# A change to a kernel

A Trainium2 kernel in raw Bass for eight cores. Each change is traced through the code before it is run; then its result is given, and at the end why.

## The inputs

From the reference program:

~~~python
D_MODEL = 1024
BATCH = 4
SEQ = 8192
DEPTH = 1
MIX_WIDTH = D_MODEL
POOL_WIDTH = MIX_WIDTH // 2
POOL_WINDOWS = (2, 4, 8, 16)
N_POOL_GROUPS = len(POOL_WINDOWS)
POOL_GROUP_DIM = POOL_WIDTH // N_POOL_GROUPS
ATTN_WIDTH = MIX_WIDTH - POOL_WIDTH
HEAD_DIM = 64
N_HEADS = ATTN_WIDTH // HEAD_DIM
DILATED_PATTERNS = ((128, 1), (512, 4), (2048, 16))
BLOCK = 128
N_BUCKETS = 32
MAX_DISTANCE = 2048
D_FF = 4 * D_MODEL
NORM_EPS = 1e-6
NEG_INF = -1e30
def setup_inputs(seed: int = 0) -> dict:
    key = jax.random.key(seed)
    ks = jax.random.split(key, 12)
    f32 = jnp.float32
    nrm = lambda k, shape, scale: jax.random.normal(k, shape, f32) * scale
    return {
        "x": nrm(ks[0], (BATCH, SEQ, D_MODEL), 1.0),
        "mix_norm_g": 1.0 + nrm(ks[1], (D_MODEL,), 0.02),
        "w_in": nrm(ks[2], (D_MODEL, POOL_WIDTH + 3 * ATTN_WIDTH), D_MODEL ** -0.5),
        "pool_w": nrm(ks[3], (N_POOL_GROUPS, POOL_GROUP_DIM, POOL_GROUP_DIM), POOL_GROUP_DIM ** -0.5),
        "pool_scale": 1.0 + nrm(ks[4], (POOL_WIDTH,), 0.02),
        "q_norm_g": 1.0 + nrm(ks[5], (HEAD_DIM,), 0.02),
        "k_norm_g": 1.0 + nrm(ks[6], (HEAD_DIM,), 0.02),
        "rel_bias": nrm(ks[7], (N_BUCKETS, N_HEADS), 0.1),
        "w_out": nrm(ks[8], (MIX_WIDTH, D_MODEL), MIX_WIDTH ** -0.5),
        "mlp_norm_g": 1.0 + nrm(ks[9], (D_MODEL,), 0.02),
        "w_up": nrm(ks[10], (D_MODEL, D_FF), D_MODEL ** -0.5),
        "w_down": nrm(ks[11], (D_FF, D_MODEL), D_FF ** -0.5),
    }
~~~

## The kernel

This version passes the check below. Parts that the changes do not touch are left out, as marked.

~~~python
import math
import numpy as np
import concourse.bass as bass
import concourse.mybir as mybir
from concourse.bass_utils import run_bass_kernel_spmd
F32 = mybir.dt.float32
BF16 = mybir.dt.bfloat16
ALU = mybir.AluOpType
AF = mybir.ActivationFunctionType
NCORES = 8
D = 1024
SEQ = 8192
NOWN = 4096
CH = 2048
NCTX = 3 * CH
NBLK = NCTX // 512
DFF = 4096
EPS = 1e-6
NEG = -30000.0
DILS = (1, 4, 16)
POOLW = (2, 4, 8, 16)
NW = 14
def _bucket(n):
    if n < 16:
        return n
    d_f = np.float32(max(n, 1))
    val = np.log(d_f / np.float32(16)) / np.float32(math.log(2048 / 16)) * np.float32(16)
    return min(16 + int(np.int32(val)), 31)
# ... lines 29 to 44 left out
def _host_consts(half):
    oh, mk = _bias_consts()
    invc = np.zeros((128, 64), np.float32)
    for g, w in enumerate(POOLW):
        for r in range(4):
            for il in range(4):
                invc[:, g * 16 + r * 4 + il] = 1.0 / (min(4 * il + r + 1, w) if half == 0 else w)
    hv = np.full((128, 64), 1.0 if half == 1 else 0.0, np.float32)
    return dict(c_oh=oh, c_mk=mk, c_id=np.eye(128, dtype=np.float32), c_invc=invc, c_hv=hv)
class Plan:
    def __init__(self):
        self.steps = []
        self.total = {}
        self.n = {}
        self.banks = list(range(8))
        self.zs = []
        self.ev_end = {}
        self.open = set()
    def count(self, name):
        i = self.n.get(name, 0)
        self.n[name] = i + 1
        return i
    def bump(self, sem, by=1):
        v = self.total.get(sem, 0)
        self.total[sem] = v + by
        return v
    def bank(self, b=None):
        if b is None:
            b = next(x for x in self.banks if x not in self.open)
        self.banks.remove(b)
        self.banks.append(b)
        return b, self.bump("mb%d" % b)
    def add(self, kind, **k):
        k["kind"] = kind
        self.steps.append(k)
        return k
    def join(self, names):
        self.steps.append(dict(kind="JOIN", totals={n: self.total[n] for n in names if n in self.total}))
def x_load(P, b):
    if b:
        P.bump("x_ld%d" % (b % 3), 32)
    P.add("XL", b=b, free_mm=P.n.get("mm_end%d" % (b - 3), 0))
def x_square(P, b, s, eng):
    P.add("XQ", b=b, s=s, eng=eng, n=P.bump("x_sq_" + eng))
def x_sum(P, b, sq):
    bank, use = P.bank()
    P.bump("x_on")
    P.bump("x_rs")
    P.add("XO", b=b, bank=bank, use=use, sq=sq, free=P.ev_end.get(b - 2))
def x_column(P, b):
    P.bump("x_dg")
    P.bump("x_rt")
    P.add("XT", b=b)
def w_load(P, what):
    P.add("WL", what=what, mm=P.total.get("mm", 0))
def w_fold(P, what, kts):
    for kt in kts:
        P.add("WF", what=what, kt=kt, n=P.bump("ws_" + what))
def proj_group(P, pend, b, what, e):
    own = b >= 4
    bank, use = P.bank(e if b == 0 and what == "k" else None)
    mm = P.bump("mm")
    k = dict(b=b, what=what, e=e, bank=bank, use=use, mm=mm)
    P.ev_end[b] = (bank, use)
    if what in ("q", "k"):
        k.update(z=P.count("z"), zn=P.bump("z_mul_" + what), raw_free=P.zs[-4] if len(P.zs) >= 4 else None)
        P.zs.append((what, k["zn"]))
    elif what == "u":
        if own and e == 0:
            P.bump("u_carry")
    P.add("G", **k)
    if what in ("q", "k"):
        pend.append([1, lambda: square_qk(P, k)])
        pend.append([3, lambda: finish_qk(P, k)])
    elif what == "v" and e == 3:
        P.bump("vst", 16)
        uses = [(s["bank"], s["use"]) for s in P.steps if s["kind"] == "G" and s["b"] == b and s["what"] == "v"]
        P.add("VS", b=b, uses=uses)
    elif what == "u" and e == 3 and own:
        uses = [(s["bank"], s["use"]) for s in P.steps if s["kind"] == "G" and s["b"] == b and s["what"] == "u"]
        pend.append([1, lambda: window_a(P, b, 0, uses)])
        pend.append([2, lambda: window_b(P, b, 0, 0)])
        pend.append([2, lambda: window_b(P, b, 0, 1)])
        for g in range(2):
            pend.append([3 + g, lambda g=g: pool_out(P, b, g)])
            pend.append([4 + g, lambda g=g: pool_mix(P, b, g)])
        pend.append([4, lambda: window_a(P, b, 1, uses)])
        for o in range(4):
            pend.append([5 + o, lambda o=o: window_b(P, b, 1, o)])
        for g in range(2, 4):
            pend.append([7 + g, lambda g=g: pool_out(P, b, g)])
            pend.append([8 + g, lambda g=g: pool_mix(P, b, g)])
def square_qk(P, k):
    P.bump("z_sq")
    P.add("ZQ", z=k["z"], bank=k["bank"], use=k["use"])
def finish_qk(P, k):
    z = k["z"]
    bank, use = P.bank()
    P.bump("k_bones")
    P.bump("k_rs")
    P.bump("zst%d" % (z % 5), 16)
    P.add("ZB", z=z, zn=k["zn"], bank=bank, use=use, what=k["what"], e=k["e"], b=k["b"], rs_free=P.zs[z - 2] if z >= 2 else None)
def window_a(P, b, half, uses):
    P.add("WA", b=b, half=half, uses=uses, at=P.bump("w_a", 2), free_wb=P.total.get("w_b", 0), free_up=P.total.get("u_pool", 0))
def window_b(P, b, half, o):
    P.add("WB", b=b, half=half, o=o, at=P.bump("w_b"), w_a=P.total["w_a"], free_up=P.total.get("u_pool", 0))
def pool_out(P, b, g):
    edge = b == 4
    k = dict(b=b, g=g, edge=edge, i=P.bump("u_pool"), w_a=P.total["w_a"], w_b=P.total["w_b"])
    if edge:
        k["edge_n"] = P.bump("u_edge", 2)
    P.add("UP", **k)
def pool_mix(P, b, g):
    bank, use = P.bank()
    i = P.bump("u_mm")
    P.bump("ust%d" % (i % 2), 16)
    P.add("UM", b=b, g=g, i=i, bank=bank, use=use)
def tick(pend):
    for d in pend:
        d[0] -= 1
    while True:
        due = [d for d in pend if d[0] <= 0]
        if not due:
            return
        d = due[0]
        pend.remove(d)
        d[1]()
OWN_ORDER = "u0 q0 u1 u2 q1 u3 v0 q2 v1 q3 v2 k0 v3 k1 k2 k3".split()
HALO_ORDER = "k0 v0 k1 v1 k2 v2 k3 v3".split()
LAST_ORDER = "q0 k0 v0 q1 k1 v1 q2 k2 v2 q3 k3 v3 u0 u1 u2 u3".split()
FIRST_ORDER = "k0 k1 k2 k3 v0 v1 v2 v3".split()
def block_thunks(P, pend, b, sq_next):
    order = LAST_ORDER if b >= 10 else OWN_ORDER if b >= 4 else (["u0", "u1", "u2", "u3"] if b == 3 else []) + (HALO_ORDER if b else FIRST_ORDER)
    n = len(order)
    at = {}
    def put(frac, f):
        at.setdefault(min(n - 1, int(n * frac)), []).append(f)
    if b + 2 < NBLK and b:
        put(0, lambda: x_load(P, b + 2))
    if b == 0:
        put(0.4, lambda: w_fold(P, "v", range(8)))
    if b in (1, 2):
        what = "uq"[b - 1]
        put(0, lambda: w_load(P, what))
        for s in range(4):
            put(0.55 + 0.12 * s, lambda s=s: w_fold(P, what, (2 * s, 2 * s + 1)))
    if b + 1 < NBLK:
        for s in range(4):
            put(0.25 + 0.1 * s, lambda s=s: x_square(P, b + 1, s, sq_next))
        put(0.75, lambda: x_sum(P, b + 1, sq_next))
        put(0.9, lambda: x_column(P, b + 1))
    def thunk(i):
        proj_group(P, pend, b, order[i][0], int(order[i][1]))
        for f in at.get(i, ()):
            f()
        tick(pend)
        if i == n - 1:
            P.n["mm_end%d" % b] = P.total["mm"]
    return [lambda i=i: thunk(i) for i in range(n)]
def table_first(P):
    uses = [P.bank() for _ in range(3)]
    P.bump("f_mm", 3)
    P.bump("fd_st", 16)
    P.add("TF", uses=uses)
def table_load(P, pw):
    P.bump("hk_ld%d" % pw, 16)
    P.add("TH", pw=pw)
def table_exp(P, pw, hg):
    P.bump("t_exp")
    P.add("TM", pw=pw, hg=hg)
def convert(P):
    i = P.count("conv")
    P.bump("conv_o" if i < 2 else "conv_u" if i < 10 else "conv_d%d" % (i - 10), 16)
    P.add("CONV", i=i)
def unit_list():
    units = [(2, -1, [(2 * i, 0), (2 * i + 1, 0)]) for i in range(8)]
    for g in range(4):
        units += [(0, g, [(0, 4 * g), (0, 4 * g + 1)]), (0, g, [(0, 4 * g + 2), (0, 4 * g + 3)])]
        units += [(1, g, [(0, g), (1, g)]), (1, g, [(2, g), (3, g)])]
    return units
UNITS = unit_list()
def pair_loads(P, c, j):
    pi = (c - 1) * 4 + j
    kl_free = (pi - 1) * 48 if pi >= 2 else 0
    out = [(kl_free, "KL", dict(c=c, j=j, slot=pi % 2, use=pi // 2, free=kl_free))]
    for hh in range(2):
        H = 2 * pi + hh
        fr = 24 * (H - 1) if pi else 0
        out.append((fr, "QL", dict(c=c, j=j, hh=hh, free=fr)))
    first = (pi - 1) * 48 + 24
    out.append((first + 8 if pi else 0, "VL2", dict(c=c, j=j, use=pi, free=first + 8 if pi else 0)))
    for g in range(-1, 4):
        fr = first + 8 + 4 * (min(g + 1, 3) + 1)
        out.append((fr if pi else 0, "VL1", dict(c=c, j=j, g=g, use=pi, free=fr if pi else 0)))
    return out
def emit_load(P, kind, k):
    if kind == "KL":
        P.bump("kl%d" % k["slot"], 16)
        k["stores"] = {n: P.total[n] for n in ("zst0", "zst1", "zst2", "zst3", "zst4")}
    elif kind == "QL":
        P.bump("ql%d" % k["hh"], 16)
        k["stores"] = {n: P.total[n] for n in ("zst0", "zst1", "zst2", "zst3", "zst4")}
    elif kind == "VL2":
        P.bump("vl2", 32)
        k["stores"] = {"vst": P.total["vst"]}
    else:
        P.bump("vl1_%d" % (k["g"] + 1), 32)
        k["stores"] = {"vst": P.total["vst"]}
    P.add(kind, **k)
PROJ_SEMS = ("x_ld0 x_ld1 x_ld2 x_sq_act x_sq_pool x_on x_rs x_dg x_rt mm u_carry u_pool u_edge u_mm ust0 ust1 w_a w_b "
             "z_sq k_bones k_rs z_mul_q z_mul_k zst0 zst1 zst2 zst3 zst4 vst").split()
def attention(P, pend, loads, fill, conv_at):
    n = 2 * 8 * 24
    fill = list(fill)
    for idx in range(0, n + 2, 2):
        for i in ((idx, idx + 1) if idx < n else ()):
            H, s = i // 24, i % 24
            p, g, blocks = UNITS[s]
            c, j, hh = 1 + H // 8, (H % 8) // 2, H % 2
            bank = 2 + i % 2
            use = P.bump("mb%d" % bank)
            P.bump("sc")
            P.bump("p_mul")
            P.add("S", c=c, i=i, H=H, s=s, p=p, blocks=blocks, j=j, hh=hh, bank=bank, use=use)
        while fill and fill[0][0] <= idx + 1:
            fill.pop(0)[1]()
        if idx in conv_at:
            convert(P)
        tick(pend)
        tick(pend)
        for i in ((idx - 2, idx - 1) if idx >= 2 else ()):
            H, s = i // 24, i % 24
            p, g, blocks = UNITS[s]
            c, j, hh = 1 + H // 8, (H % 8) // 2, H % 2
            P.bump("pv")
            P.add("PV", c=c, i=i, H=H, s=s, p=p, blocks=blocks, j=j, hh=hh,
                  sums=None if i else [P.total["mb%d" % b] for b in range(4, 8)])
            if s >= 8 and s % 4 == 3:
                on = P.bump("o_ln")
                P.bump("o_cp")
                P.add("ON", H=H, hh=hh, g=g, i=i, on=on, pair=H // 2)
                if hh:
                    def ex(H=H, j=j, c=c, g=g, on=on):
                        y = P.bump("o_ex")
                        P.bump("y_mul")
                        P.bump("yst%d" % (y % 2), 16)
                        P.add("OY", pair=H // 2, j=j, c=c, g=g, y=y, on=on)
                    pend.append([2, ex])
            for ld in [x for x in loads if x[0] <= i + 1 and (x[2]["c"] == 1 or P.n.get("kv_end"))]:
                loads.remove(ld)
                emit_load(P, ld[1], ld[2])
    while pend:
        tick(pend)
    assert not fill
def spread(fill, start, end):
    return [(start + int((end - start) * i / len(fill)), f) for i, f in enumerate(fill)]
def mlp_items():
    items = [("o", 0, m, 0) for m in range(8)] + [("n", 0, 0, 0)] + [("-", 0, 0, 0)] * 8
    for B in range(8):
        items += [("u", B, f, 0) for f in range(32)]
        for gi in range(32):
            items.append(("d", B, gi // 4, gi % 4))
            if B < 7:
                if gi < 16 and gi % 2 == 0:
                    items.append(("o", B + 1, gi // 2, 0))
                if gi == 20:
                    items.append(("n", B + 1, 0, 0))
    return items
ITEMS = mlp_items()
TILES = [it for it in ITEMS if it[0] in "oud"]
TILE_AT = {it: w for w, it in enumerate(TILES)}
def load_weight(P):
    w = P.count("lw")
    if w < len(TILES):
        P.bump("wr%d" % (w % NW), 16)
        P.add("LW", wt=w, tile=TILES[w])
def first_weights(P):
    for _ in range(NW):
        load_weight(P)
def load_mix(P, B):
    P.bump("mix_ld", 16)
    P.add("LM", B=B, stores={n: P.total[n] for n in ("ust0", "ust1", "yst0", "yst1")},
          free=TILE_AT[("o", B - 1, 7, 0)] + 1 if B else 0)
def load_resid(P, B):
    P.bump("xr_ld%d" % (B % 2), 16)
    P.add("XR", B=B)
def mlp_item(P, it):
    what, B, m, q = it
    if what == "-":
        return
    if what == "n":
        bank, use = P.bank()
        P.bump("c_on")
        P.bump("c_rs")
        P.bump("c_nm", 8)
        P.add("CN", B=B, bank=bank, use=use)
        return
    w = TILE_AT[it]
    P.bump("wc")
    if what == "o":
        bank, use = P.bank()
        P.bump("c_sq")
        P.add("CO", B=B, m=m, wt=w, bank=bank, use=use, ct_free=TILE_AT[("u", B - 1, 31, 0)] + 1 if B else 0)
    elif what == "u":
        bank, use = P.bank()
        P.bump("ff")
        P.add("CU", B=B, f=m, wt=w, u=P.count("u"), bank=bank, use=use, ff_free=TILE_AT[("d", B - 1, 7, 3)] + 1 if B else 0)
        if B < 7 and m == 4:
            load_resid(P, B + 1)
        if B < 7 and m == 28:
            load_mix(P, B + 1)
    else:
        if q == 0:
            P.d_bank = P.bank()
            P.open.add(P.d_bank[0])
        bank, use = P.d_bank
        if q == 3:
            P.open.discard(bank)
            P.banks.remove(bank)
            P.banks.append(bank)
            P.bump("st%d" % ((B % 2) * 8 + m), 16)
        P.add("CD", B=B, m=m, q=q, wt=w, bank=bank, use=use)
    load_weight(P)
def make_plan():
    P = Plan()
    pend = []
# ... lines 371 to 376 left out
    P.add("GJ")
    P.banks = [4, 5, 6, 7, 0, 1, 2, 3]
    x_sum(P, 0, "act")
    x_column(P, 0)
    for b in range(4):
        for i, t in enumerate(block_thunks(P, pend, b, "act")):
            t()
            if b == 3 and i == 8:
                table_first(P)
    tab = [lambda pw=pw: table_load(P, pw) for pw in range(6)]
    tab += [lambda pw=pw, hg=hg: table_exp(P, pw, hg) for pw in range(6) for hg in range(2)]
    for b in range(4, 8):
        for i, t in enumerate(block_thunks(P, pend, b, "act" if b < 7 else "pool")):
            t()
            if tab and i % 3 == 1:
                tab.pop(0)()
            if i == 12 and b in (5, 7):
                convert(P)
    for t in tab:
        t()
    while pend:
        tick(pend)
    loads = [ld for c in (1, 2) for j in range(4) for ld in pair_loads(P, c, j)]
    for ld in [x for x in loads if x[0] == 0]:
        loads.remove(ld)
        emit_load(P, ld[1], ld[2])
    P.banks = [b for b in P.banks if b < 2]
    def kv_end():
        P.n["kv_end"] = 1
    def joined():
        P.join(PROJ_SEMS)
        first_weights(P)
        load_resid(P, 0)
    proj = [t for b in range(8, 12) for t in block_thunks(P, pend, b, "pool")]
    for t in proj[:16]:
        t()
    items = [lambda it=it: mlp_item(P, it) for it in ITEMS]
    cut = ITEMS.index(("u", 3, 20, 0))
    fill = spread(proj[16:], 0, 180)
    fill += [(172, kv_end), (192, joined), (194, lambda: load_mix(P, 0))] + spread(items[:cut], 198, 386)
    fill.sort(key=lambda x: x[0])
    attention(P, pend, loads, fill, tuple(range(6, 150, 18)) + tuple(range(152, 232, 10)))
    P.banks += [2, 3]
    for t in items[cut:]:
        t()
    return P
def build():
    nc = bass.Bass("TRN2", target_bir_lowering=False)
    def din(name, shape, dt=F32):
        return nc.dram_tensor(name, list(shape), dt, kind="ExternalInput").ap()
    xT = din("xT", [NBLK, 128, 8 * 512])
# ... lines 428 to 443 left out
    out = nc.dram_tensor("out", [8, 8, 128, 512], F32, kind="ExternalOutput").ap()
    wo_bf = nc.dram_tensor("wo_bf", [2, 128, 4096], BF16).ap()
    wup_bf = nc.dram_tensor("wup_bf", [8, 128, 4096], BF16).ap()
    wdn_bf = nc.dram_tensor("wdn_bf", [8, 128, 4096], BF16).ap()
    fd = nc.dram_tensor("fd", [8, 1536], F32).ap()
    ksc = nc.dram_tensor("ksc", [4, 128, NCTX], BF16).ap()
    qsc = nc.dram_tensor("qsc", [4, 128, NOWN], BF16).ap()
    vsc = nc.dram_tensor("vsc", [4, NCTX, 192], BF16).ap()
    mixs = nc.dram_tensor("mixs", [8, 128, NOWN], BF16).ap()
    def sb(name, shape, dt):
        return nc.alloc_sbuf_tensor(name, list(shape), dt)
    ARENA = 210432
    arena = sb("arena", [128, ARENA // 2], BF16)
# ... lines 457 to 461 left out
    ps = nc.alloc_psum_tensor("ps", [128, 8 * 512], F32)
    def bank(i):
        return ps[:, i * 512:(i + 1) * 512]
    class Carver:
        def __init__(self, at=0):
            self.at = at
        def take(self, nbytes, dt=BF16):
            a = arena[:, self.at // 2:(self.at + nbytes) // 2]
            self.at += nbytes
            assert self.at <= ARENA, self.at
            return a if dt == BF16 else a.bitcast(F32)
    invc = small[:, 0:64]
    pscale = small[:, 64:68]
# ... lines 475 to 483 left out
    A = Carver()
    winv = A.take(32768).rearrange("p (u k e) -> p u k e", u=4, k=8)
    aT = [A.take(8192).rearrange("p (k t) -> p k t", k=8) for _ in range(3)]
    xsq = A.take(8192).rearrange("p (k t) -> p k t", k=8)
    rstd = [A.take(2048, F32) for _ in range(2)]
    raw = [A.take(2048, F32) for _ in range(4)]
    sq = [A.take(1024) for _ in range(3)]
    rsqk = [A.take(2048, F32) for _ in range(2)]
    zs = [A.take(1024) for _ in range(5)]
    diag = A.take(2048, F32).rearrange("p (e t) -> p e t", e=4)
    identf = A.take(512, F32)
    vs = A.take(6144).rearrange("p (j r d) -> p j r d", j=4, r=4)
    ub = A.take(8448, F32).rearrange("p (g r c) -> p g r c", g=4, r=4)
    ubf = ub.rearrange("p g r c -> p g (r c)")
    l1 = A.take(4224, F32).rearrange("p (g r c) -> p g r c", g=2, r=4)
    l1f = l1.rearrange("p g r c -> p g (r c)")
    l2 = A.take(4224, F32).rearrange("p (g r c) -> p g r c", g=2, r=4)
    pooled = [A.take(1024) for _ in range(2)]
    us = [A.take(1024) for _ in range(2)]
    C_END = A.at
    tabs = A.take(12288)
    tabv = tabs.rearrange("p (n w q) -> p n w q", n=24, w=2)
    mark = A.at
    Kr = [A.take(8192).rearrange("p (w t) -> p w t", w=2) for _ in range(2)]
    qr = [A.take(4096) for _ in range(2)]
# ... lines 509 to 511 left out
    PT = [A.take(1024) for _ in range(4)]
    num = A.take(8192, F32)
    rden = A.take(8192, F32)
    ys = [A.take(1024) for _ in range(2)]
    T = Carver(mark)
    ohs = T.take(6144, F32)[0:32, :]
    mks = T.take(6144, F32)[0:8, :]
    fs = T.take(6144, F32)[0:8, :]
    rb = T.take(32, F32)[0:32, :]
    wst = [T.take(16384, F32).rearrange("p (k e) -> p k e", k=8) for _ in range(2)]
    hk = [T.take(4096, F32).rearrange("p (h q) -> p h q", h=8) for _ in range(6)]
    C = Carver()
    wring = [C.take(2048).rearrange("p (k c) -> p k c", k=8) for _ in range(NW)]
    cT = C.take(8192).rearrange("p (k t) -> p k t", k=8)
    ffT = C.take(32768).rearrange("p (f t) -> p f t", f=32)
    hT = [C.take(16384, F32).rearrange("p (m t) -> p m t", m=8) for _ in range(2)]
    mixb = C.take(8192).rearrange("p (k t) -> p k t", k=8)
    rl = [C.take(2048, F32) for _ in range(2)]
    rstc = C.take(2048, F32)
    assert C.at <= C_END, C.at
    class Once:
        def __init__(self, e):
            self.e = e
            self.passed = {}
        def wait_ge(self, sem, value):
            if self.passed.get(sem.name, 0) < value:
                self.passed[sem.name] = value
                self.e.wait_ge(sem, value)
    P = make_plan()
    names = sorted(set(P.total) | {"ld_act", "ld_pool", "g_mix", "idn", "eps", "gq", "hvc", "v_ones", "xp0", "xp1", "xp2", "xp3",
                                   "wl_k0", "wl_k1", "wl_k2", "wl_k3", "wl_v0", "wl_v1", "wl_v2", "wl_v3", "wl_u", "wl_q", "q_zero"})
    S = {n: nc.alloc_semaphore(name=n) for n in names}
    def r4(ap):
        return ap.rearrange("p (r a) -> p r a", r=4)
    def qcols(t, p, r, n):
        if p == 0:
            v = t.rearrange("p (b r a) -> p b r a", b=4, r=4)
            return v[:, n // 4, :, 32 * (n % 4):32 * (n % 4) + 32]
        if p == 1:
            return t[:, 512 * n + 128 * r:512 * n + 128 * r + 128]
        v = t.rearrange("p (b c) -> p b c", b=4)
        o = 128 * (r % 4) + r // 4
        return v[:, :, o:o + 125:4]
    def kcols(t, p, r, n):
        o = 128 * DILS[p] * n + r
        return t[:, o:o + 127 * DILS[p] + 1:DILS[p]]
    def vstat(p, r, n, wh, hh):
        n = n - 1 + wh
        if p == 2:
            t = X2[:, wh, r, :]
        else:
            t = X1[:, n + 1, :] if p == 0 else X1[:, 17 + 4 * (n + 1) + r, :]
        return t[:, 64 * hh:64 * hh + 128]
    def pe(e):
        ew = Once(e)
        ew.wait_ge(S["eps"], 5)
        for k in P.steps:
# ... lines 569 to 603 left out
            elif kind == "ZB":
                ew.wait_ge(S["z_sq"], k["z"] + 1)
                if k["use"]:
                    ew.wait_ge(S["mb%d" % k["bank"]], k["use"])
                e.matmul(bank(k["bank"]), lhsT=bones[:], rhs=sq[k["z"] % 3], start=True, stop=True).then_inc(S["k_bones"], 1)
            elif kind == "UM":
                ew.wait_ge(S["ld_pool"], 16)
# ... lines 611 to 706 left out
    def act(e):
        ew = Once(e)
# ... lines 709 to 720 left out
        for k in P.steps:
# ... lines 722 to 739 left out
            elif kind == "ZQ":
                z = k["z"]
                ew.wait_ge(S["mb%d" % k["bank"]], k["use"] + 1)
                if z >= 3:
                    ew.wait_ge(S["k_bones"], z - 2)
                e.activation(out=sq[z % 3], in_=raw[z % 4], func=AF.Square).then_inc(S["z_sq"], 1)
            elif kind == "ZB":
                z = k["z"]
                ew.wait_ge(S["k_bones"], z + 1)
                if k["rs_free"]:
                    ew.wait_ge(S["z_mul_" + k["rs_free"][0]], k["rs_free"][1] + 1)
                e.activation(out=rsqk[z % 2], in_=bank(k["bank"]), func=AF.Ln, scale=1.0 / 64, bias=eps_t).then_inc(S["mb%d" % k["bank"]], 1)
                ew.wait_ge(S["mb%d" % k["bank"]], k["use"] + 1)
                e.activation(out=rsqk[z % 2], in_=rsqk[z % 2], func=AF.Exp, scale=-0.5).then_inc(S["k_rs"], 1)
            elif kind == "UM":
                i = k["i"]
# ... lines 756 to 759 left out
            elif kind == "TM":
# ... lines 761 to 768 left out
                else:
                    src = bass.AP(src.tensor, src.offset + 127, [list(src.ap[0]), [128, 4], [-1, 128]])
                e.activation(out=dst, in_=src, func=AF.Exp).then_inc(S["t_exp"], 1)
            elif kind == "S":
                i, b = k["i"], k["bank"]
# ... lines 774 to 808 left out
    def dve(e):
        ew = Once(e)
# ... lines 811 to 818 left out
        for k in P.steps:
# ... lines 820 to 839 left out
            elif kind == "G":
                b, what, ei, bk = k["b"], k["what"], k["e"], k["bank"]
                if what != "v":
                    ew.wait_ge(S["x_rs"], b + 1)
                    ew.wait_ge(S["mm"], k["mm"] + 1)
                if what == "u":
                    if ei == 0 and b >= 4:
                        if b > 4:
                            ew.wait_ge(S["u_pool"], 4 * (b - 4))
                        e.tensor_copy(out=ub[:, :, :, 0:4], in_=ub[:, :, :, 128:132]).then_inc(S["u_carry"], 1)
                    if b >= 4:
                        ew.wait_ge(S["u_carry"], b - 3)
                        e.tensor_tensor(out=ub[:, ei, :, 4:132], in0=r4(bank(bk)), in1=r4(rstd[b % 2]), op=ALU.mult).then_inc(S["mb%d" % bk], 1)
                    else:
                        e.tensor_tensor(out=ub[:, ei, :, 128:132], in0=bank(bk)[:, 0:16].rearrange("p (r c) -> p r c", r=4),
                                        in1=r4(rstd[b % 2])[:, :, 124:128], op=ALU.mult).then_inc(S["mb%d" % bk], 1)
                elif what == "v":
                    ew.wait_ge(S["x_rt"], b + 1)
                    ew.wait_ge(S["mm"], k["mm"] + 1)
                    if b and ei == 0:
                        ew.wait_ge(S["vst"], 16 * b)
                    if ei == 0 and b == 0:
                        ew.wait_ge(S["hvc"], 16)
                        hva = bass.AP(hvt.tensor, hvt.offset, [list(hvt.ap[0]), [0, 4], [0, 4], [1, 64]])
                        e.tensor_copy(out=vs[:, :, :, 64:128], in_=hva).then_inc(S["v_ones"], 1)
                    elif ei == 0 and b == 4:
                        e.memset(vs[:, :, :, 64:128], 1.0).then_inc(S["v_ones"], 1)
                    dst = vs[:, :, ei, :].rearrange("p j (t d) -> p j t d", t=3)[:, :, 0:3:2, :]
                    e.tensor_scalar(out=dst, in0=bank(bk).rearrange("p (j t d) -> p j t d", j=4, t=2), scalar1=rtok[b % 2][:, ei:ei + 1],
                                    scalar2=None, op0=ALU.mult).then_inc(S["mb%d" % bk], 1)
                else:
                    if k["raw_free"]:
                        ew.wait_ge(S["z_mul_" + k["raw_free"][0]], k["raw_free"][1] + 1)
                    e.tensor_tensor(out=raw[k["z"] % 4], in0=bank(bk), in1=rstd[b % 2], op=ALU.mult).then_inc(S["mb%d" % bk], 1)
            elif kind == "ZB":
                z = k["z"]
                if k["what"] == "q":
                    if not z_first:
                        ew.wait_ge(S["ld_act"], 144)
                        e.scalar_tensor_tensor(out=gq_s, in0=gq_s, scalar=0.125, in1=gk_s, op0=ALU.mult, op1=ALU.mult).then_inc(S["gq"], 1)
                        z_first.append(z)
                    ew.wait_ge(S["gq"], 1)
                    ew.wait_ge(S["k_rs"], z + 1)
                    if z >= 5:
                        ew.wait_ge(S["zst%d" % (z % 5)], 16 * (z // 5))
                    e.scalar_tensor_tensor(out=zs[z % 5], in0=raw[z % 4], scalar=gq_s, in1=rsqk[z % 2],
                                           op0=ALU.mult, op1=ALU.mult).then_inc(S["z_mul_q"], 1)
            elif kind == "WA":
                g0 = 2 * k["half"]
                for (bk, use) in k["uses"]:
                    ew.wait_ge(S["mb%d" % bk], use + 1)
                if k["free_up"]:
# ... lines 892 to 897 left out
            elif kind == "UP":
                i, g, b = k["i"], k["g"], k["b"]
                src = (l1[:, 0], l2[:, 1], l1[:, 0], l2[:, 1])[g]
                dst = r4(pooled[i % 2])
                ew.wait_ge(S["w_b"], k["w_b"])
                ew.wait_ge(S["w_a"], k["w_a"])
                if i >= 2:
                    ew.wait_ge(S["u_mm"], i - 1)
                t = e.scalar_tensor_tensor(out=dst, in0=src[:, :, 4:132], scalar=1.0 / POOLW[g], in1=ub[:, g, :, 4:132],
                                           op0=ALU.mult, op1=ALU.subtract)
                if not k["edge"]:
                    t.then_inc(S["u_pool"], 1)
                else:
# ... lines 911 to 915 left out
                    ew.wait_ge(S["u_edge"], k["edge_n"] + 2)
                    e.tensor_tensor(out=dst[:, :, 0:4], in0=t16.rearrange("p (r c) -> p r c", r=4), in1=ub[:, g, :, 4:8],
                                    op=ALU.subtract).then_inc(S["u_pool"], 1)
            elif kind == "TF":
                for i, (b, use) in enumerate(k["uses"]):
                    ew.wait_ge(S["f_mm"], i + 1)
                    e.tensor_tensor(out=fs[:, i * 512:(i + 1) * 512], in0=bank(b)[0:8, :],
                                    in1=mks[:, i * 512:(i + 1) * 512], op=ALU.add).then_inc(S["mb%d" % b], 1)
            elif kind == "TM" and k["pw"] == 0 and k["hg"] == 1:
                ew.wait_ge(S["fd_st"], 16)
                e.memset(qr[0][64:128, :], 0.0).then_inc(S["q_zero"], 1)
# ... lines 927 to 965 left out
    def pool(e):
        ew = Once(e)
        e.dma_start(out=hvt, in_=c_hv).then_inc(S["hvc"], 16)
        for k in P.steps:
# ... lines 970 to 993 left out
            elif kind == "ZB":
                z = k["z"]
                if k["what"] == "k":
                    ew.wait_ge(S["k_rs"], z + 1)
                    if z >= 5:
                        ew.wait_ge(S["zst%d" % (z % 5)], 16 * (z // 5))
                    e.tensor_tensor(out=zs[z % 5].rearrange("p (a r) -> p r a", r=4), in0=r4(raw[z % 4]), in1=r4(rsqk[z % 2]),
                                    op=ALU.mult).then_inc(S["z_mul_k"], 1)
            elif kind == "WB":
                o = k["o"]
                ew.wait_ge(S["w_a"], k["w_a"])
                if k["at"]:
                    ew.wait_ge(S["w_b"], k["at"])
                if k["free_up"]:
                    ew.wait_ge(S["u_pool"], k["free_up"])
# ... lines 1009 to 1034 left out
    def sp(e):
        ew = Once(e)
        for what in "kv":
# ... lines 1038 to 1040 left out
        for k in P.steps:
            kind = k["kind"]
            if kind == "WL":
                what = k["what"]
                ew.wait_ge(S["ws_" + ("k" if what == "u" else "v")], 8)
                ew.wait_ge(S["mm"], k["mm"])
                e.dma_start(out=wst["uq".index(what)].rearrange("p k e -> p (k e)"),
                            in_=w_in["uqkv".index(what)]).then_inc(S["wl_" + what], 16)
            elif kind == "VS":
                b = k["b"]
                for (bk, use) in k["uses"]:
                    ew.wait_ge(S["mb%d" % bk], use + 1)
                ew.wait_ge(S["v_ones"], 1 if b < 4 else 2)
                dst = vsc[:, b * 512:(b + 1) * 512, :].rearrange("j (i r) d -> i j (r d)", r=4)
                e.dma_start(out=dst, in_=vs.rearrange("p j r d -> p j (r d)")).then_inc(S["vst"], 16)
            elif kind == "ZB":
                z, b, j = k["z"], k["b"], k["e"]
                ew.wait_ge(S["z_mul_" + k["what"]], k["zn"] + 1)
                dst = ksc[j, :, b * 512:(b + 1) * 512] if k["what"] == "k" else qsc[j, :, (b - 4) * 512:(b - 3) * 512]
                e.dma_start(out=dst, in_=zs[z % 5]).then_inc(S["zst%d" % (z % 5)], 16)
            elif kind == "UM":
                i, b = k["i"], k["b"]
                ew.wait_ge(S["mb%d" % k["bank"]], k["use"] + 1)
                e.dma_start(out=mixs[k["g"], :, (b - 4) * 512:(b - 3) * 512], in_=us[i % 2]).then_inc(S["ust%d" % (i % 2)], 16)
            elif kind == "TF":
                for b, use in k["uses"]:
                    ew.wait_ge(S["mb%d" % b], use + 1)
                e.dma_start(out=fd, in_=fs).then_inc(S["fd_st"], 16)
            elif kind == "TH":
                pw = k["pw"]
                ew.wait_ge(S["fd_st"], 16)
                e.dma_start(out=hk[pw], in_=bass.AP(fd.tensor, pw * 256 + 1, [[1, 128], [1536, 8], [1, 128]])).then_inc(S["hk_ld%d" % pw], 16)
            elif kind == "KL":
                c, j, slot = k["c"], k["j"], k["slot"]
                ew.wait_ge(S["t_exp"], 12)
                for n, v in k["stores"].items():
                    ew.wait_ge(S[n], v)
                if k["free"]:
                    ew.wait_ge(S["sc"], k["free"])
                e.dma_start(out=Kr[slot], in_=ksc[j, :, (c - 1) * CH:(c + 1) * CH].rearrange("p (w t) -> p w t", w=2)).then_inc(S["kl%d" % slot], 16)
            elif kind == "QL":
                c, j, hh = k["c"], k["j"], k["hh"]
                ew.wait_ge(S["t_exp"], 12)
                ew.wait_ge(S["q_zero"], 2)
                for n, v in k["stores"].items():
                    ew.wait_ge(S[n], v)
                if k["free"]:
# ... lines 1088 to 1090 left out
            elif kind == "VL2":
                c, j = k["c"], k["j"]
                for n, v in k["stores"].items():
                    ew.wait_ge(S[n], v)
                if k["free"]:
# ... lines 1096 to 1099 left out
            elif kind == "VL1":
                c, j, g = k["c"], k["j"], k["g"]
                for n, v in k["stores"].items():
                    ew.wait_ge(S[n], v)
                if k["free"]:
# ... lines 1105 to 1116 left out
            elif kind == "JOIN":
                for n, v in k["totals"].items():
                    ew.wait_ge(S[n], v)
            elif kind == "LM":
                for n, v in k["stores"].items():
                    ew.wait_ge(S[n], v)
                if k["free"]:
                    ew.wait_ge(S["wc"], k["free"])
                e.dma_start(out=mixb, in_=mixs[:, :, k["B"] * 512:(k["B"] + 1) * 512].rearrange("k p t -> p k t")).then_inc(S["mix_ld"], 16)
            elif kind == "XR":
                B = k["B"]
# ... lines 1128 to 1150 left out
        for i in range(16):
            ew.wait_ge(S["st%d" % i], P.total["st%d" % i])
    sqbase = {k["b"]: k["n"] for k in P.steps if k["kind"] == "XQ" and k["s"] == 0}
    with nc.allow_non_contiguous_dma(reason="small constant loads"), nc.Block() as block:
# ... lines 1155 to 1160 left out
_NC_CACHE = {}
# ... lines 1162 to 1199 left out
~~~

## The check

Each version is built for the chip and then run in the instruction-level simulator with its race detector on. The run must end, and the outputs must be finite and agree with the reference within bounds. A version can fail by a data race, a semaphore race, a deadlock, NaN or inf, wrong values, a read of memory that it has not written, or a refusal by the build. The simulator fills memory that was never written with NaN and refuses most reads of bytes that still belong to an earlier tile.

## Change 1, to the kernel above

~~~diff
--- before.py
+++ after.py
@@ -100,6 +100,10 @@
 def w_fold(P, what, kts):
     for kt in kts:
         P.add("WF", what=what, kt=kt, n=P.bump("ws_" + what))
+POOL_GROUPS = (1, 2, 2, 3, 5, 4, 6, 4, 5, 6, 7, 8, 9, 11, 10, 12)
+POOL_PAIRS = (1, 1, 1, 2, 3, 2, 3, 2, 3, 3, 3, 3, 5, 6, 5, 6)
+def vs_buffer(b):
+    return b % 2 if b < 8 else 0
 def proj_group(P, pend, b, what, e):
     own = b >= 4
     bank, use = P.bank(e if b == 0 and what == "k" else None)
@@ -112,28 +116,33 @@
     elif what == "u":
         if own and e == 0:
             P.bump("u_carry")
+    if what == "v":
+        k["vs_free"] = P.total.get("vst%d" % vs_buffer(b), 0)
     P.add("G", **k)
     if what in ("q", "k"):
         pend.append([1, lambda: square_qk(P, k)])
-        pend.append([3, lambda: finish_qk(P, k)])
+        pend.append([2 if P.n.get("pairs") else 3, lambda: finish_qk(P, k)])
     elif what == "v" and e == 3:
-        P.bump("vst", 16)
+        vb = vs_buffer(b)
+        P.bump("vst%d" % vb, 16)
         uses = [(s["bank"], s["use"]) for s in P.steps if s["kind"] == "G" and s["b"] == b and s["what"] == "v"]
-        P.add("VS", b=b, uses=uses)
+        P.add("VS", b=b, vb=vb, uses=uses)
     elif what == "u" and e == 3 and own:
         uses = [(s["bank"], s["use"]) for s in P.steps if s["kind"] == "G" and s["b"] == b and s["what"] == "u"]
-        pend.append([1, lambda: window_a(P, b, 0, uses)])
-        pend.append([2, lambda: window_b(P, b, 0, 0)])
-        pend.append([2, lambda: window_b(P, b, 0, 1)])
+        late = POOL_PAIRS if P.n.get("pairs") else POOL_GROUPS
+        at = iter(late)
+        pend.append([next(at), lambda: window_a(P, b, 0, uses)])
+        pend.append([next(at), lambda: window_b(P, b, 0, 0)])
+        pend.append([next(at), lambda: window_b(P, b, 0, 1)])
         for g in range(2):
-            pend.append([3 + g, lambda g=g: pool_out(P, b, g)])
-            pend.append([4 + g, lambda g=g: pool_mix(P, b, g)])
-        pend.append([4, lambda: window_a(P, b, 1, uses)])
+            pend.append([next(at), lambda g=g: pool_out(P, b, g)])
+            pend.append([next(at), lambda g=g: pool_mix(P, b, g)])
+        pend.append([next(at), lambda: window_a(P, b, 1, uses)])
         for o in range(4):
-            pend.append([5 + o, lambda o=o: window_b(P, b, 1, o)])
+            pend.append([next(at), lambda o=o: window_b(P, b, 1, o)])
         for g in range(2, 4):
-            pend.append([7 + g, lambda g=g: pool_out(P, b, g)])
-            pend.append([8 + g, lambda g=g: pool_mix(P, b, g)])
+            pend.append([next(at), lambda g=g: pool_out(P, b, g)])
+            pend.append([next(at), lambda g=g: pool_mix(P, b, g)])
 def square_qk(P, k):
     P.bump("z_sq")
     P.add("ZQ", z=k["z"], bank=k["bank"], use=k["use"])
@@ -174,7 +183,7 @@
 LAST_ORDER = "q0 k0 v0 q1 k1 v1 q2 k2 v2 q3 k3 v3 u0 u1 u2 u3".split()
 FIRST_ORDER = "k0 k1 k2 k3 v0 v1 v2 v3".split()
 def block_thunks(P, pend, b, sq_next):
-    order = LAST_ORDER if b >= 10 else OWN_ORDER if b >= 4 else (["u0", "u1", "u2", "u3"] if b == 3 else []) + (HALO_ORDER if b else FIRST_ORDER)
+    order = LAST_ORDER if b >= 7 else OWN_ORDER if b >= 4 else (["u0", "u1", "u2", "u3"] if b == 3 else []) + (HALO_ORDER if b else FIRST_ORDER)
     n = len(order)
     at = {}
     def put(frac, f):
@@ -197,7 +206,8 @@
         proj_group(P, pend, b, order[i][0], int(order[i][1]))
         for f in at.get(i, ()):
             f()
-        tick(pend)
+        if not P.n.get("pairs"):
+            tick(pend)
         if i == n - 1:
             P.n["mm_end%d" % b] = P.total["mm"]
     return [lambda i=i: thunk(i) for i in range(n)]
@@ -246,13 +256,13 @@
         k["stores"] = {n: P.total[n] for n in ("zst0", "zst1", "zst2", "zst3", "zst4")}
     elif kind == "VL2":
         P.bump("vl2", 32)
-        k["stores"] = {"vst": P.total["vst"]}
+        k["stores"] = {n: P.total[n] for n in ("vst0", "vst1")}
     else:
         P.bump("vl1_%d" % (k["g"] + 1), 32)
-        k["stores"] = {"vst": P.total["vst"]}
+        k["stores"] = {n: P.total[n] for n in ("vst0", "vst1")}
     P.add(kind, **k)
 PROJ_SEMS = ("x_ld0 x_ld1 x_ld2 x_sq_act x_sq_pool x_on x_rs x_dg x_rt mm u_carry u_pool u_edge u_mm ust0 ust1 w_a w_b "
-             "z_sq k_bones k_rs z_mul_q z_mul_k zst0 zst1 zst2 zst3 zst4 vst").split()
+             "z_sq k_bones k_rs z_mul_q z_mul_k zst0 zst1 zst2 zst3 zst4 vst0 vst1").split()
 def attention(P, pend, loads, fill, conv_at):
     n = 2 * 8 * 24
     fill = list(fill)
@@ -271,7 +281,6 @@
         if idx in conv_at:
             convert(P)
         tick(pend)
-        tick(pend)
         for i in ((idx - 2, idx - 1) if idx >= 2 else ()):
             H, s = i // 24, i % 24
             p, g, blocks = UNITS[s]
@@ -289,7 +298,7 @@
                         P.bump("y_mul")
                         P.bump("yst%d" % (y % 2), 16)
                         P.add("OY", pair=H // 2, j=j, c=c, g=g, y=y, on=on)
-                    pend.append([2, ex])
+                    pend.append([1, ex])
             for ld in [x for x in loads if x[0] <= i + 1 and (x[2]["c"] == 1 or P.n.get("kv_end"))]:
                 loads.remove(ld)
                 emit_load(P, ld[1], ld[2])
@@ -385,22 +394,19 @@
                 table_first(P)
     tab = [lambda pw=pw: table_load(P, pw) for pw in range(6)]
     tab += [lambda pw=pw, hg=hg: table_exp(P, pw, hg) for pw in range(6) for hg in range(2)]
+    loads = [ld for c in (1, 2) for j in range(4) for ld in pair_loads(P, c, j)]
     for b in range(4, 8):
         for i, t in enumerate(block_thunks(P, pend, b, "act" if b < 7 else "pool")):
             t()
-            if tab and i % 3 == 1:
+            if tab and i % 2 == 1:
                 tab.pop(0)()
-            if i == 12 and b in (5, 7):
+            if (b, i) in ((4, 8), (5, 2), (5, 10), (6, 2), (6, 10)):
                 convert(P)
-    for t in tab:
-        t()
-    while pend:
-        tick(pend)
-    loads = [ld for c in (1, 2) for j in range(4) for ld in pair_loads(P, c, j)]
-    for ld in [x for x in loads if x[0] == 0]:
-        loads.remove(ld)
-        emit_load(P, ld[1], ld[2])
-    P.banks = [b for b in P.banks if b < 2]
+            if b == 7 and i == 14:
+                assert not tab
+                for ld in [x for x in loads if x[0] == 0]:
+                    loads.remove(ld)
+                    emit_load(P, ld[1], ld[2])
     def kv_end():
         P.n["kv_end"] = 1
     def joined():
@@ -408,14 +414,16 @@
         first_weights(P)
         load_resid(P, 0)
     proj = [t for b in range(8, 12) for t in block_thunks(P, pend, b, "pool")]
-    for t in proj[:16]:
+    for t in proj[:6]:
         t()
+    P.banks = [b for b in P.banks if b < 2]
+    P.n["pairs"] = 1
     items = [lambda it=it: mlp_item(P, it) for it in ITEMS]
     cut = ITEMS.index(("u", 3, 20, 0))
-    fill = spread(proj[16:], 0, 180)
-    fill += [(172, kv_end), (192, joined), (194, lambda: load_mix(P, 0))] + spread(items[:cut], 198, 386)
+    fill = spread(proj[6:], 0, 160)
+    fill += [(154, kv_end), (176, joined), (186, lambda: load_mix(P, 0))] + spread(items[:cut], 190, 386)
     fill.sort(key=lambda x: x[0])
-    attention(P, pend, loads, fill, tuple(range(6, 150, 18)) + tuple(range(152, 232, 10)))
+    attention(P, pend, loads, fill, tuple(range(4, 144, 14)) + (206, 222, 238))
     P.banks += [2, 3]
     for t in items[cut:]:
         t()
@@ -492,7 +500,7 @@
     zs = [A.take(1024) for _ in range(5)]
     diag = A.take(2048, F32).rearrange("p (e t) -> p e t", e=4)
     identf = A.take(512, F32)
-    vs = A.take(6144).rearrange("p (j r d) -> p j r d", j=4, r=4)
+    vs = [A.take(6144).rearrange("p (j r d) -> p j r d", j=4, r=4)]
     ub = A.take(8448, F32).rearrange("p (g r c) -> p g r c", g=4, r=4)
     ubf = ub.rearrange("p g r c -> p g (r c)")
     l1 = A.take(4224, F32).rearrange("p (g r c) -> p g r c", g=2, r=4)
@@ -519,6 +527,8 @@
     fs = T.take(6144, F32)[0:8, :]
     rb = T.take(32, F32)[0:32, :]
     wst = [T.take(16384, F32).rearrange("p (k e) -> p k e", k=8) for _ in range(2)]
+    vs.append(T.take(6144).rearrange("p (j r d) -> p j r d", j=4, r=4))
+    T.at = mark + 26656
     hk = [T.take(4096, F32).rearrange("p (h q) -> p h q", h=8) for _ in range(6)]
     C = Carver()
     wring = [C.take(2048).rearrange("p (k c) -> p k c", k=8) for _ in range(NW)]
@@ -856,15 +866,16 @@
                 elif what == "v":
                     ew.wait_ge(S["x_rt"], b + 1)
                     ew.wait_ge(S["mm"], k["mm"] + 1)
-                    if b and ei == 0:
-                        ew.wait_ge(S["vst"], 16 * b)
-                    if ei == 0 and b == 0:
+                    vb = vs_buffer(b)
+                    if k["vs_free"]:
+                        ew.wait_ge(S["vst%d" % vb], k["vs_free"])
+                    if ei == 0 and b < 2:
                         ew.wait_ge(S["hvc"], 16)
                         hva = bass.AP(hvt.tensor, hvt.offset, [list(hvt.ap[0]), [0, 4], [0, 4], [1, 64]])
-                        e.tensor_copy(out=vs[:, :, :, 64:128], in_=hva).then_inc(S["v_ones"], 1)
-                    elif ei == 0 and b == 4:
-                        e.memset(vs[:, :, :, 64:128], 1.0).then_inc(S["v_ones"], 1)
-                    dst = vs[:, :, ei, :].rearrange("p j (t d) -> p j t d", t=3)[:, :, 0:3:2, :]
+                        e.tensor_copy(out=vs[vb][:, :, :, 64:128], in_=hva).then_inc(S["v_ones"], 1)
+                    elif ei == 0 and b in (4, 5):
+                        e.memset(vs[vb][:, :, :, 64:128], 1.0).then_inc(S["v_ones"], 1)
+                    dst = vs[vb][:, :, ei, :].rearrange("p j (t d) -> p j t d", t=3)[:, :, 0:3:2, :]
                     e.tensor_scalar(out=dst, in0=bank(bk).rearrange("p (j t d) -> p j t d", j=4, t=2), scalar1=rtok[b % 2][:, ei:ei + 1],
                                     scalar2=None, op0=ALU.mult).then_inc(S["mb%d" % bk], 1)
                 else:
@@ -1050,9 +1061,9 @@
                 b = k["b"]
                 for (bk, use) in k["uses"]:
                     ew.wait_ge(S["mb%d" % bk], use + 1)
-                ew.wait_ge(S["v_ones"], 1 if b < 4 else 2)
+                ew.wait_ge(S["v_ones"], min(b + 1, 2) if b < 4 else min(b - 1, 4))
                 dst = vsc[:, b * 512:(b + 1) * 512, :].rearrange("j (i r) d -> i j (r d)", r=4)
-                e.dma_start(out=dst, in_=vs.rearrange("p j r d -> p j (r d)")).then_inc(S["vst"], 16)
+                e.dma_start(out=dst, in_=vs[k["vb"]].rearrange("p j r d -> p j (r d)")).then_inc(S["vst%d" % k["vb"]], 16)
             elif kind == "ZB":
                 z, b, j = k["z"], k["b"], k["e"]
                 ew.wait_ge(S["z_mul_" + k["what"]], k["zn"] + 1)
@@ -1069,6 +1080,8 @@
             elif kind == "TH":
                 pw = k["pw"]
                 ew.wait_ge(S["fd_st"], 16)
+                ew.wait_ge(S["ws_u"], 8)
+                ew.wait_ge(S["ws_q"], 8)
                 e.dma_start(out=hk[pw], in_=bass.AP(fd.tensor, pw * 256 + 1, [[1, 128], [1536, 8], [1, 128]])).then_inc(S["hk_ld%d" % pw], 16)
             elif kind == "KL":
                 c, j, slot = k["c"], k["j"], k["slot"]
~~~

### Trace

1. Hunks in order.
 - `POOL_GROUPS`, `POOL_PAIRS`, `vs_buffer`: new delays; v stage buffer is b%2 below block 8, else 0.
 - `proj_group`: `vs_free`; `vst` becomes `vst0`/`vst1`; `finish_qk` delay becomes 2 under `pairs`.
 - `block_thunks`: `LAST_ORDER` from b=7; no tick in a thunk under `pairs`.
 - `emit_load`, `PROJ_SEMS`: wait on both vst semaphores.
 - `attention`: one tick per pair; `ex` delay becomes 1.
 - `make_plan`: tables at odd i, converts moved, first loads at b=7 i=14, attention after 6 thunks of block 8, new fill positions.
 - SBUF: `vs` is a list; `vs[1]` lies after `wst`; `hk` moves to mark+26656.
 - DVE v branch, SP `VS`: buffer and `v_ones` counts. SP `TH`: waits `ws_u`, `ws_q`.

2. Pool delays. Does `window_a` of half 1 overwrite l1 or l2 before UP0 and UP1 are planned? Under `POOL_GROUPS`, UP0 is at 3, UP1 at 4, WA1 at 4, and UP1 was appended earlier, so `due[0]` takes it first. Under `POOL_PAIRS`, UP0, UP1 and WA1 are all at 2, in that order. WA1 then records `free_up` with both UPs counted. UM0 and UM1 (3) precede UP2 and UP3 (5), so `u_mm` is satisfiable. Closed.

3. `ub` reuse. Block 4 has u3 at index 5, so UP3 (delay 10) falls at index 14, before block 5's u0 waits `u_pool` 4. Block 7's u3 is at 15; after 6 ticks of block 8, UP3 needs three more, while block 8's u0 is six thunks on at about 2.75 idx each. Closed.

4. v_ones. Increments come at b=0, 1, 4, 5. `VS` waits 1, 2, 2, 2 for b=0..3, then 3, 4, 4, 4. For b=4, `vs_free` is `vst0`=32 (blocks 0 and 2), so the memset follows the store of block 2. Block 8 waits `vst0`=64 (blocks 0, 2, 4, 6). The counts agree.

5. Tables. There are 18 entries and 8 odd indices a block: 16 in blocks 4 and 5 and 2 by i=3 of block 6, so `assert not tab` holds. Converts: 5 + 10 + 3 = 18, as the old 2 + 8 + 8.

6. First loads. k3 of block 7 is at index 10; its ZB fires at 12. v3 is at 11, where `VS` is planned. At i=14 the totals for zst and vst therefore contain block 7. `kv_end` at 154: block 11's v3 is the 54th of 58 fill thunks, near 146, so it precedes. `joined` at 176 follows u3 near 157 plus six ticks (about 169). Closed.

7. T layout relative to mark. ohs, mks and fs take 18432; rb ends at 18464; wst runs 18464..51232; `vs[1]` is 51232..57376. hk runs 26656..51232, over wst. Can an hk load overwrite wst while a fold reads it? `ew.wait_ge(S["ws_u"], 8)` and the `ws_q` wait precede the DMA, and the eight u folds and eight q folds are counted there. hk misses fs and `vs[1]`. Closed. The peak of T is 57376, below the old 75808, so space is not at issue.

8. Who else owns 51232..57376? Carver A restarts at mark: Kr 16384, qr 8192 (24576), then omitted lines 509 to 511, then PT, num, rden, ys. `vstat` needs X1 with 37 slots of 192 bf16 (14208 bytes) and X2 with 32 (12288 bytes), giving at least 51072 before PT. The upper bound: C_END adds up to 119808, tabs make mark 132096, and 210432 − 132096 = 78336 remain. PT, num, rden and ys take 22528, so PT starts at most at 55808. PT[0], 1024 bytes starting between 51072 and 55808, overlaps `vs[1]` wherever it starts in that span.

9. Is the last read of `vs[1]` finished before PT[0] is written? The reader is the DMA `VS` of b=7, completing `vst1` to 64. Waits on `vst1`: the DVE v branch for b=3, 5, 7 (at most 48); VL2 and VL1 (64); JOIN (64, far later). Blocks 8 and up use `vs_buffer` 0 and never wait `vst1`. The name is new, so unseen unchanged lines do not name it.

10. Could the wait in VL2 cover the first score? The order on SP at i=14 is, for pair 0, KL, QL hh=0, QL hh=1, VL2, VL1. KL and QL `stores` hold only zst0..4, plus `t_exp` and `q_zero`. Unit 0 uses Kr[0] and qr[0], whose DMAs issue before the `vst1` wait. S 0 to 3 stand before PV 0 in the plan, and V is needed only by PV. So scores, exponentials and the P product for i=0..3 have no printed dependence on `vst1`=64. The S bodies are omitted; score, exp and product have no use for V.

11. Could another chain run from SP after VL2 back to PT's writer? Block 8's ZB of z=48 waits the store of z=43 and z=51 that of z=46, all issued before i=14. UM 12 and 13 use stores of UM 10 and 11; UM 14, which would need UM 12's store, has delay 11 and fires several pairs into attention. XL at block 8's start feeds block 10, and block 9's x was planned at block 7's start. None gives the order in time.

12. Does a zst wait imply `VS` is complete, since z=47's store is issued later on the same queue? The Trainium skill's DMA page states that completion is not FIFO per issuing engine and advises the completion semaphore. It also says a semaphore write lands only after earlier writes of that SDMA engine, yet a later DMA says nothing about engines it does not use. The `VS` source AP and the z store may both span 16 engines, but nothing printed turns that into a wait on `vst1`. The order is therefore not established.

13. Does the old code have the same hole? Before, bytes from 51232 on belonged to hk, whose readers are TM; KL waits `t_exp` 12, so PT followed them through Kr. Putting `vs[1]` there replaced a reader covered by `t_exp` with a DMA reader covered only by `vst1`. PT is not covered by the VL waits.

14. Remaining: attention uses banks 2 and 3 through `use` counts, and `sums` totals for banks 4 to 7 are taken at PV 0, after the pool was cut to banks 0 and 1. No deadlock appears in the plan order.

15. Forecast: the fault met first is an unordered overlap between block 7's store out of `vs[1]` and the first writes of PT. In time the store probably ends earlier, so values would likely stay right, but the race detector should report it. The omitted S bodies are the remaining doubt.

Verdict before the run: it fails with a data race (chance of passing: 24 in 100).

### Result

The version passed the check.

## Why change 1 passed

A near version failed with a data race:

~~~text
RaceCondition: Single-core race (core 0)
WRITE(arena) without proper synchronization with prior op WRITE(arena) that updates hk_ld5 to 16, but this WRITE only waited on hk_ld5 >= 0. The prior op is SDMA packets on HWDGE queue of SP (qSPDynamicHW) engines 0,1,2,3,4,5,6,7,8,9,10,11,12,13,14,15 (#42 on engine 0).
Prior Instruction I-20164 :  SP DMACopy out=[dt.float32@arena_set+44816:[[52608, 128], [128, 8], [1, 128]]] in=[dt.float32@fd_set+1281:[[1, 128], [1536, 8], [1, 128]]] queue=qSPDynamicHW mode=Copy oob_is_err=True cce_op=AluOpType.bypass single_packet=False ant_dge_precooked=True  update:S[hk_ld5]+=16
[cut]
~~~

From that version to this one:

~~~diff
--- before.py
+++ after.py
@@ -184,5 +184,5 @@
 FIRST_ORDER = "k0 k1 k2 k3 v0 v1 v2 v3".split()
 def block_thunks(P, pend, b, sq_next):
-    order = LAST_ORDER if b == 7 or b >= 10 else OWN_ORDER if b >= 4 else (["u0", "u1", "u2", "u3"] if b == 3 else []) + (HALO_ORDER if b else FIRST_ORDER)
+    order = LAST_ORDER if b >= 7 else OWN_ORDER if b >= 4 else (["u0", "u1", "u2", "u3"] if b == 3 else []) + (HALO_ORDER if b else FIRST_ORDER)
     n = len(order)
     at = {}
@@ -529,5 +529,5 @@
     wst = [T.take(16384, F32).rearrange("p (k e) -> p k e", k=8) for _ in range(2)]
     vs.append(T.take(6144).rearrange("p (j r d) -> p j r d", j=4, r=4))
-    T.at = mark + 26688
+    T.at = mark + 26656
     hk = [T.take(4096, F32).rearrange("p (h q) -> p h q", h=8) for _ in range(6)]
     C = Carver()
~~~

It most easily breaks in the arena. `vs.append(T.take(6144)...)` starts at 18464 + 32768 = mark+51232. `T.at = mark + 26656` puts the end of six 4096-byte `hk` tiles at the same mark+51232: no shared byte. Inside `wst`, the two `ws_` waits before `TH` protect the folds.

The near version had 26688, so `hk[5]` ended at 51264 and took the first 32 bytes of `vs[1]`. The message fits: 44816 × 4 = 179264 = mark + 47168 with mark 132096, the start of that `hk[5]`. That load is planned at block 4, i = 11. The other differing line reorders only blocks 8 and 9, and so moves neither this load nor block 5's writes. The other writer is cut off; likely it is block 5's v0 `tensor_scalar`, which waits on `vst1` and never on `hk_ld5`. The rule, from code and message: an SP load and another engine's overlapping write need a wait between them.

The later reuse by attention buffers likely holds because `KL` and `QL` wait on every `zst` total. The z = 46 and z = 47 stores are issued after block 7's `VS`, all with 128 partitions outermost, hence on 16 engines. The DMA page of the Trainium skill says a semaphore increment lands only after every earlier write of that SDMA engine. The detector's use of this is not shown.

On a chip. No chip run of this version is shown, and a pass in the simulator leaves that open.

The trace in hindsight. Step 12 went wrong: "The order is therefore not established." It demanded a wait on `vst1` itself and leaned on the skill's warning about a later k = 1 DMA, without computing k. Both APs lead with 128 partitions, so k = 16 for `VS` and for the z stores, and full `zst1` and `zst2` counts cover `VS`'s writes, hence its reads.

Steps 10 and 11 share the slip. `VS` is planned inside thunk 11; z = 46 and z = 47 fire in the ticks ending thunks 11 and 12. Step 10 is right that KL's and QL's `stores` hold "only zst0..4", but missed that these totals include z = 46 and z = 47. Step 11 dismissed the z = 46 store as "issued before i=14", where what counts is that it follows `VS`; the z = 43 store does not. The recount needed only `finish_qk` at delay 3 and `LAST_ORDER`. Steps 13 and 15 repeat the false finding. Step 7 closed the tested risk correctly, with the exact bytes.

To carry over. When a change overlays a stage buffer on a loaded table, add both ends up in bytes. Before calling a DMA read unordered with later reuse, compute k for it and for later DMAs whose full counts are waited on.
